# A change to a kernel

A Trainium2 kernel in raw Bass. Each change is traced through the code before it is run; then its result is given, and at the end why.

## The inputs

From the reference program:

~~~python
D_MODEL = 1024
BATCH = 1
SEQ = 256
DEPTH = 2
CTX_LEN = 256
GRID_W = 64
EPS = 1e-6
A_HEADS = 4
A_QK = 128
A_V = 256
A_WIDTH = A_HEADS * A_V
A_CHUNK = 64
F_BIAS_LO = 3.0
F_BIAS_HI = 6.0
B_HEADS = 8
B_QK = 64
B_V = 128
B_WIDTH = B_HEADS * B_V
B_QBLOCK = 128
ROPE_AXIS_DIM = B_QK // 2
ROPE_THETA = 10000.0
C_GROUPS = 4
C_GROUP_DIM = 256
C_WIDTH = C_GROUPS * C_GROUP_DIM
N_BRANCH = 3
COL_SIZES = (
    A_HEADS * A_QK, A_HEADS * A_QK, A_WIDTH, 4 * A_HEADS, A_WIDTH, A_WIDTH,
    B_HEADS * 2 * B_QK, B_HEADS * 2 * B_QK, B_WIDTH, B_WIDTH,
    C_WIDTH, C_WIDTH,
    N_BRANCH * D_MODEL,
)
D_IN = 2 * A_HEADS * A_QK + 3 * A_WIDTH + 4 * A_HEADS + 4 * B_HEADS * B_QK + 2 * B_WIDTH + 2 * C_WIDTH + N_BRANCH * D_MODEL
HEAD_DIM = 64
MEM_LEN = 256
Q_BLOCK = 128
NEG = -1e30
A_HEADS_2 = 8
A_KV_HEADS = 2
B_KV_HEADS = 2
B_WINDOW = 128
C_HEADS = 8
C_Q_RANK = 256
C_KV_RANK = 128
C_NOPE = 64
C_ROPE = 32
C_V = 64
D_HEADS = 8
D_WIN_R = 8
D_WIN_C = 16
X_HEADS = 4
def setup_inputs(seed=0):
    out = dict(first_inputs(seed))
    for name, value in second_inputs(seed + 1).items():
        if name != "x":
            out[name + "_2"] = value
    return out
def setup_inputs(seed=0):
    import zlib
    import numpy as np
    out = dict(_drawn_inputs(seed))
    spreads = {}
    factors = {'norm_w': 7.103,
     'a_norm_w': 8.0,
     'q_norm_w': 8.0,
     'k_norm_w': 8.0,
     'lambda_q1': 6.69,
     'lambda_k1': 5.162,
     'lambda_q2': 5.05,
     'lambda_k2': 6.487,
     'subln_w': 8.0,
     'g_mix_2': 3.146,
     'g_qa_2': 8.0,
     'g_ka_2': 8.0,
     'sink_b_2': 64.0,
     'g_cq_2': 8.0,
     'g_ckv_2': 8.0,
     'rpb_d_2': 4.803,
     'g_xq_2': 7.324,
     'g_mem_2': 4.435,
     'g_ffn_2': 3.16}
    for name, (base, spread) in spreads.items():
        noise = np.random.default_rng([zlib.crc32(name.encode()), seed]).standard_normal(out[name].shape)
        drawn = base * np.exp(spread * noise) if base else spread * noise
        out[name] = jnp.asarray(drawn.astype(out[name].dtype))
    for name, factor in factors.items():
        out[name] = (out[name] * factor).astype(out[name].dtype)
    return out
~~~

## The kernel

This version passes the check below. Parts that the changes do not touch are left out, as marked.

~~~python
import math
from contextlib import ExitStack
import numpy as np
import concourse.bass as bass
from concourse import mybir
F32 = mybir.dt.float32
F32R = mybir.dt.float32r
I32 = mybir.dt.int32
ALU = mybir.AluOpType
ACT = mybir.ActivationFunctionType
AX = mybir.AxisListType.X
EPS = 1e-6
# ... lines 13 to 22 left out
def plan_units():
    us = []
    def add(tag, parts, k0=0, kn=8, kind="conv"):
# ... lines 26 to 47 left out
    for l in range(2):
# ... lines 49 to 51 left out
        qk = lambda h: add("a_qk", [("w_in", l, r(128 * h, 128 * h + 128)),
# ... lines 53 to 143 left out
    def mark(self, *events, by=1):
        self.n += by
        for event in events:
            self.at[event] = self.n
        return self.sem, by
# ... lines 149 to 154 left out
    def wait_ge(self, signal, *events):
        if not self.real:
            return
        v = max(signal.at[event] for event in events)
        if self.seen.get(signal.name, 0) < v:
            self.seen[signal.name] = v
            self.x.wait_ge(signal.sem, v)
    def wait_own(self, signal):
        if self.real and signal.n and self.seen.get(signal.name, 0) < signal.n:
            self.seen[signal.name] = signal.n
            self.x.wait_ge(signal.sem, signal.n)
def program(nc, wpk, xin, memt, vec, tabs, tabs2, rpb, out):
    units = plan_units()
    place, seen_tags = {}, {}
    for u, (tag, kind, *_) in enumerate(units):
        place[tag, seen_tags.setdefault(tag, 0)] = u
# ... lines 171 to 178 left out
    with ctx:
        def sb(name, shape, dt=F32):
            return ctx.enter_context(nc.sbuf_tensor(name, shape, dt))
        def signal(name):
            return Signal(name, ctx.enter_context(nc.semaphore(name)))
        PS = ctx.enter_context(nc.psum_tensor("PS", [128, 8, 512], F32))
        X = sb("X", [128, 8, 512])
        HY = sb("HY", [128, 2, 8192], F32R)
        Y = sb("Y", [128, 8, 512])
# ... lines 188 to 192 left out
        TM = sb("TM", [128, 10 * 1024])
        TMG = sb("TMG", [128, 1536])
        rows = sb("rows", [128, 512])
        wtab = sb("wtab", [128, 512])
        colC = sb("colC", [128, 64])
        colS = sb("colS", [128, 64])
# ... lines 199 to 205 left out
        pe_step = signal("pe_step")
        hi_split = signal("hi_split")
        act_step = signal("act_step")
        lo_split = signal("lo_split")
        dve_step = signal("dve_step")
# ... lines 211 to 213 left out
        consts_in, rest_in, x_in, mem_in, memory_out, neg_out, bias_out, bias_in, result_out = (
# ... lines 215 to 221 left out
        ident, o1024, o64, o128, o256, one = (tab(n) for n in (128, 1, 2, 1, 4, 4))
        CS = tab(1536).rearrange("p (t c) -> p t c", t=2)
        rope1 = tab(512).rearrange("p (t c) -> p t c", t=2)
        perm1, mf, mb = tab(128), tab(128), tab(128)
# ... lines 226 to 230 left out
        def tm(off, shape):
            n = int(np.prod(shape))
            v = TM[:, off:off + n]
            if len(shape) == 2:
                v = v.rearrange("p (a b) -> p a b", a=shape[0])
            elif len(shape) == 3:
                v = v.rearrange("p (a b c) -> p a b c", a=shape[0], b=shape[1])
            return v
        def bank(b):
            return PS[:, b]
# ... lines 241 to 245 left out
        Yf = Y[:].rearrange("p k t -> p (k t)")
# ... lines 247 to 279 left out
        mem_sq = TMG[:, 512:1536].rearrange("p (a t) -> p a t", a=4)
# ... lines 281 to 285 left out
        BB = Y[:].rearrange("p (q a) (h r k) -> p q (a h) r k", q=2, h=2, r=4)
        def lay(l):
# ... lines 288 to 294 stand in the diff
        dirs = (slice(0, 4), slice(32, 36))
# ... lines 296 to 321 stand in the diff
        b_v = [tm(4608 + 1024 * i, [4, 2, 128]) for i in range(2)]
        b_z = [tm(6656 + 1024 * i, [4, 2, 128]) for i in range(2)]
        b_wt = [tm(8704 + 512 * i, [512]) for i in range(2)]
        b_yt = [x.rearrange("p (i c) -> p i c", i=4) for x in (tm(9728, [512]), TMG[:, 1024:1536])]
        b_p = TMG[:, 0:1024].rearrange("p (m k) -> p m k", m=2)
# ... lines 327 to 334 left out
        def b_chunk(l, n):
            p, c = divmod(n, B_PER[l])
            i0 = 2 * l
# ... lines 338 to 416 left out
        def written(s, n_heads):
            last = n_heads // 2
# ... lines 419 to 438 left out
        def tensor_program(P):
            free = {}
            def mm(o, l, r, start=True, stop=True):
                return P.x.matmul(o, l, r, start=start, stop=stop)
            def turned(o, i):
                p = i.shape[0]
                return P.x.transpose(o, i, ident[0:p, 0:p])
# ... lines 446 to 488 left out
            def spread(b, y, n, g, at_, *events):
                m = 128 // g
                for i in range(n // 128):
                    c = y[:, at_ + g * i:at_ + g * i + g]
                    for q in range(g):
                        t = mm(bank(b)[m * q:m * q + m, 128 * i:128 * i + 128], c[:, q:q + 1].to_broadcast([128, m]), ident)
                t.then_inc(*pe_step.mark(*events))
            def ada_unit(q):
# ... lines 497 to 500 left out
                    P.wait_ge(*row_copied(q - 1))
                elif q >= 2:
# ... lines 503 to 509 stand in the diff
                w = unit_view(first_slots[early[u]] if u in early else raw[:, ring_slot(u)], u)
                for k in range(8):
                    j = 32 * (k % 4)
                    t = mm(bank(ada_bank(q))[j:j + 32, 0:256], scv[:, k], w[:, k, 0:256], k < 4, k >= 4)
                t.then_inc(*pe_step.mark(("ada_row", q), ("unit", u)))
            def ada_turn(q):
# ... lines 516 to 518 left out
                if 15 <= q < 21:
                    P.wait_ge(*free[6])
# ... lines 521 to 524 left out
            def lam(l):
# ... lines 526 to 528 left out
                mm(bank(6)[:, 0:2], one[0:64, 0:1].to_broadcast([64, 128]), small[0:64, 0:2]).then_inc(*pe_step.mark(("lam", l)))
# ... lines 530 to 566 left out
            def branch_a(l):
                t0, N = lay(l)
                i0 = t0 // 128
# ... lines 570 to 577 left out
                def first_units(lag):
                    ug, uq = place["gate", l], place["a_qk", 4 * l]
                    if l:
                        keep(6, 2)
                    for k in range(8 + lag):
                        if k < 8:
                            chunk(bank(2), ug, 0, k, 0, 512, ("gate", l), ("unit", ug))
                        if k == lag and l == 0:
                            P.wait_ge(act_step, ("mem_v", 1))
# ... lines 587 to 596 stand in the diff
                    u = place["a_v", 4 * l + h]
                    o = a_v_bank(l, h, b)
                    if o == b:
                        P.wait_ge(act_step, (("a_q", "a_k")[b], l, h))
                    for i in range(2):
                        proj_k(bank(o)[:, 256 * i:256 * i + 256], u, H, ready, 8, 128 * (2 * b + i), ("a_v", l, h, b),
# ... lines 603 to 609 left out
                    v_half(0, b)
                def columns():
# ... lines 612 to 618 stand in the diff
                if l == 0:
                    columns()
                def o_gate(h):
                    u = place["a_o", 4 * l + h]
                    for c in range(2):
                        P.wait_ge(act_step, ("a_v", l, h, c))
                        proj_t(bank(c)[:, 0:N], u, 128 * c, 128, H, ready, 0, 8, t0, N, ("a_o", l, h, c), *([("unit", u)] if c else []))
                o_gate(0)
# ... lines 627 to 666 stand in the diff
            def outputs_turned(l, h):
                i0 = 2 * l
                P.wait_ge(act_step, ("a_hn", l, h))
                for c in range(2):
                    for i in range(i0, 4):
                        t = turned(bank(4 + c)[:, 128 * (i - i0):128 * (i - i0) + 128], a_h[:, i, 128 * c:128 * c + 128])
                    t.then_inc(*pe_step.mark(("a_yt", l, h, c)))
            def h_ready(l):
                return lambda k: (dve_step, ("H", l, k))
            def merge(l, br, last):
                t0, N = lay(l)
                def gate(u, c, j, *events):
                    if j >= 2:
                        P.wait_ge(act_step, ("m_gate", l, br, j - 2))
                    elif br == "a":
                        P.wait_ge(dve_step, ("a_z", l, 3, j))
                    else:
                        P.wait_ge(act_step, ("c_z", l, 3, j))
                    proj_t(bank(j % 2)[:, 0:N], u, c, 128, H, h_ready(l), 0, 8, t0, N, ("m_gate", l, br, j), *events)
                def value(u, c, j, *events):
# ... lines 687 to 693 stand in the diff
                    proj_t(bank(2 + j % 2)[:, 0:N], u, c, 128, YB, lambda k: ((dve_step if br == "a" else pool_step), ("YB", l, br, k)), 0, 8, t0, N,
                           ("m_value", l, br, j), *events)
                for j in range(8):
                    u = place["m_" + br, 8 * l + j]
                    if j == 0 and br == "a":
                        gate(u, 0, 0)
                        gate(u, 128, 1, ("unit", u))
                        last(3)
# ... lines 702 to 777 left out
            def slot_b(l, n):
                t0, N = lay(l)
                if pg := B_OUT[l].get(n):
                    P.wait_ge(dve_step, ("b_yo", l, *pg))
                    P.wait_ge(*free[6])
# ... lines 783 to 805 left out
                if pj := B_VALUES[l].get(n):
# ... lines 807 to 812 left out
                    for kb in range(nk // 128):
                        t = mm(bank(5)[:, 128 * i:128 * i + 128], b_wt[pj[1] % 2][:, 128 * kb:128 * kb + 128], b_v[pj[0] % 2][:, kb, a],
                               kb == 0, kb == nk // 128 - 1)
                    t.then_inc(*pe_step.mark(("b_pv", l, *pj)))
# ... lines 817 to 823 stand in the diff
                    keep(3, 5)
                P.wait_ge(*free[6])
                if l == 0:
                    for t_ in range(2):
                        for c, cols in enumerate((ident, perm1)):
                            mm(bank(6)[:, 128 * c + 64 * t_:128 * c + 64 * t_ + 64], rope1[0:64, c, 128 * t_:128 * t_ + 128],
# ... lines 830 to 835 left out
                for n in range(B_BASE[l]):
# ... lines 837 to 839 left out
                    if (a := B_QK[l].get(n % B_PER[l])) is not None:
                        for c, x in enumerate("qk"):
                            P.wait_ge(pool_step, ("b_ready", l, p, x, 1))
                            P.wait_ge(*free[6 + c])
# ... lines 844 to 848 left out
                    if half == 0:
                        if kind == "k":
                            P.wait_ge(*free[b])
# ... lines 852 to 1003 left out
            def heads(stage, n_heads, qf, kf, vf, ofun, first_s, first_t, ofree, need, between=None):
# ... lines 1005 to 1022 left out
                def denominators(p):
# ... lines 1024 to 1026 left out
                    for qt in range(2):
                        for h in (2 * p, 2 * p + 1):
# ... lines 1029 to 1031 left out
                            if qt:
                                t.then_inc(*pe_step.mark((stage, "den", h)))
# ... lines 1034 to 1041 left out
                def turns(p):
                    for h in (2 * p, 2 * p + 1):
                        P.wait_ge(act_step, (stage, "exp", h))
                        P.wait_ge(act_step, (stage, "wt", h - 2)) if p else first_t(h)
                        for kb in range(2):
                            for qt in range(2):
                                t = turned(bank(4 + h % 2)[:, 256 * kb + 128 * qt:256 * kb + 128 * qt + 128],
                                           SM[h % 4][:, qt, 128 * kb:128 * kb + 128])
                        t.then_inc(*pe_step.mark((stage, "wt", h)))
# ... lines 1051 to 1166 left out
            def latent_attention():
# ... lines 1168 to 1185 left out
                for i in range(4):
# ... lines 1187 to 1196 left out
                    if i == 1:
                        P.wait_ge(dve_step, "kr")
                        mm(bank(7)[64:96, 0:256], permc[64:96, 64:96], kr[64:96, 0]).then_inc(*pe_step.mark("kr_rot"))
# ... lines 1200 to 1372 left out
        def scalar_program(A):
            def act(o, i, f, *events, **kw):
                return A.x.activation(o, i, f, **kw).then_inc(*act_step.mark(*events))
# ... lines 1376 to 1398 left out
            def used(tag, j):
                convert(unit_after(place[tag, j]))
            def row(q):
                A.wait_ge(pe_step, ("ada_row", q))
# ... lines 1403 to 1415 left out
            def lam(l):
                if l:
                    A.wait_ge(dve_step, ("lam", l - 1))
                A.wait_ge(pe_step, ("lam", l))
                act(small[:, 2:4], bank(6)[:, 0:2], ACT.Exp, ("lam", l))
# ... lines 1421 to 1429 stand in the diff
                def v_half(h, b):
                    A.wait_ge(projected, ("a_v", l, h, b))
                    if h:
                        A.wait_ge(pe_step, ("a_out", l, h - 1, 3))
                    act(a_v[:, 2 * b:2 * b + 2, 0:256], v2(a_v_bank(l, h, b)), ACT.Copy, ("a_v", l, h, b))
                    if b:
                        used("a_v", 4 * l + h)
                A.wait_ge(projected, ("gate", l))
# ... lines 1438 to 1444 stand in the diff
                A.wait_own(act_step)
                act(a_g[:, 0], a_gt, ACT.Abs)
                A.wait_own(act_step)
                act(a_g[:, 0], a_g[:, 0], ACT.Exp, scale=-1.0)
# ... lines 1449 to 1455 stand in the diff
                    A.wait_ge(dve_step, ("a_cc", l))
                    for d in range(2):
                        act(a_cm[:, 4 * d:4 * d + 4, :], bank(7 - d)[:, 16:32].rearrange("p (j h) -> p j h", h=4), ACT.Exp,
                            ("a_cm", l), scale=-1.0)
# ... lines 1460 to 1464 left out
                def o_gate(h):
                    for c in range(2):
                        A.wait_ge(projected, ("a_o", l, h, c))
                        if h:
                            A.wait_ge(dve_step, ("a_y", l, h - 1, 1))
                        act(a_g[:, c, 0:N], bank(c)[:, 0:N], ACT.Tanh, ("a_o", l, h, c), scale=0.5)
# ... lines 1471 to 1513 stand in the diff
                    if l:
                        A.wait_ge(mem_in, "all")
                        if h >= 2:
                            A.wait_ge(dve_step, ("gmem", "squares", h - 1))
                        act(g_sq if h else g_sum, MT[:, 2 * h:2 * h + 2], ACT.Square, ("gmem", "square", h))
# ... lines 1519 to 1524 left out
            def merge(l, br, last):
# ... lines 1526 to 1537 left out
                def merged(ks):
# ... lines 1539 to 1577 left out
            def slot_b(l, n, chunk=None):
# ... lines 1579 to 1594 left out
                if pj := B_SCORES[l].get(n):
# ... lines 1596 to 1601 left out
                    for m in range(2):
                        act(b_p[:, m, 0:nk], bank(2 + m)[:, 0:nk], ACT.Exp, ("b_exp", l, *pj), bias=colS[:, 34 + m:35 + m],
                            scale=0.125, accum_out=colS[:, 36 + m:37 + m])
# ... lines 1605 to 1614 left out
            def chunk_b(l, n):
                p, kind, t_ = b_chunk(l, n)
                i = t_ // 2
                if t_ % 2:
                    A.wait_ge(projected, ("b_" + kind, l, p, t_))
                    src = bank(b_bank(l, kind, i))
                    if kind in "qk":
# ... lines 1622 to 1624 left out
                        else:
                            A.wait_ge(dve_step, ("YB", l, "a", 6))
                            A.wait_ge(pe_step, ("a_yt", l, 3, 1))
# ... lines 1628 to 1652 left out
            def branch_c(l):
# ... lines 1654 to 1667 left out
                def last(g):
# ... lines 1669 to 1761 left out
            def heads(stage, n_heads, masked, scale, sink, between):
                def first(h):
# ... lines 1764 to 1767 left out
                    for qt in range(2):
                        act(P_[:, qt], s[:, qt], ACT.Exp, (stage, "exp", h), bias=nb[:, qt:qt + 1],
                            scale=1.0 if masked(h) else scale(h, qt), accum_out=sm_[:, qt:qt + 1])
# ... lines 1771 to 1907 left out
            def second_block(l):
# ... lines 1909 to 1914 left out
                def queries(j):
                    A.wait_ge(projected, ("xq", l, j))
                    act(Q[:, 2 * j:2 * j + 2], v2(j), ACT.Copy, ("xq", l, j))
# ... lines 1918 to 1972 left out
            for k in range(8):
                A.wait_ge(x_in, "all")
# ... lines 1975 to 2015 left out
        def vector_program(D):
            def tt(o, a, b, op, *events):
                return D.x.tensor_tensor(o, a, b, op).then_inc(*dve_step.mark(*events))
            def ts(o, a, x1, x2, op0, op1, *events):
                if op1 is None:
                    return D.x.tensor_scalar(o, a, x1, None, op0).then_inc(*dve_step.mark(*events))
                return D.x.tensor_scalar(o, a, x1, x2, op0, op1).then_inc(*dve_step.mark(*events))
            def stt(o, a, s, b, op0, op1, *events):
                return D.x.scalar_tensor_tensor(out=o, in0=a, scalar=s, in1=b, op0=op0, op1=op1).then_inc(*dve_step.mark(*events))
            def cp(o, i, *events):
                return D.x.tensor_copy(o, i).then_inc(*dve_step.mark(*events))
# ... lines 2027 to 2034 left out
            def used(tag, j):
                convert(unit_after(place[tag, j]))
# ... lines 2037 to 2095 left out
            def ada_row(q):
                D.wait_ge(pe_step, ("ada_row", q))
# ... lines 2098 to 2107 left out
            def normalised(k):
                D.wait_ge(act_step, ("rs", 0))
                if k >= 4:
                    D.wait_ge(pe_step, ("ada_row", 0))
# ... lines 2112 to 2141 left out
            def branch_a(l):
                t0, N = lay(l)
                i0 = t0 // 128
# ... lines 2145 to 2153 left out
                D.x.memset(a_z[:, 1], 0.0).then_inc(*dve_step.mark())
# ... lines 2155 to 2166 left out
                if l == 0:
                    used("a_qk", 0)
                if l:
                    used_part("a_v", 4, 0)
                else:
                    used("a_v", 0)
                D.wait_ge(pe_step, ("a_cols", l))
                for d in range(2):
# ... lines 2175 to 2203 stand in the diff
                    D.wait_own(dve_step)
# ... lines 2205 to 2223 stand in the diff
                    root(colS[:, 28 + i0:32], colS[:, 20 + i0:24], colS[:, 24 + i0:28], ("a_root", l, h), eps=64 * EPS)
                    if h < 3:
                        used("a_qk", 4 * l + h + 1)
                        outputs(l, h)
                        if l == 0:
                            used("a_v", h + 1)
# ... lines 2230 to 2236 left out
            def outputs(l, h):
                t0, N = lay(l)
                for c in range(2):
                    D.wait_ge(pe_step, ("a_yt", l, h, c))
# ... lines 2241 to 2245 left out
            def merge(l, br):
                t0, N = lay(l)
                def value(j):
# ... lines 2249 to 2251 left out
                    if br == "a":
                        if l == 0 and j == 0:
                            D.wait_ge(neg_out, "all")
# ... lines 2255 to 2257 left out
                def merged(ks):
                    for k in ks:
                        D.wait_ge(act_step, ("merged", l, k))
# ... lines 2261 to 2312 left out
            def slot_b(l, n, chunk=None, unit=()):
                t0, N = lay(l)
                st = colS
                def shares(p, j):
                    nk, i = b_tile(l, j)[2], 36 + 4 * (b_group(l, p, j // 4) % 2) + j % 4
                    D.wait_ge(act_step, ("b_exp", l, p, j))
                    D.x.reciprocal(st[:, 38:39], st[:, 37:38]).then_inc(*dve_step.mark())
# ... lines 2320 to 2326 left out
                if pj := B_SCORES[l].get(n):
                    a, t_, nk = b_tile(l, pj[1])
                    D.wait_ge(pe_step, ("b_s", l, *pj))
                    D.x.reduce_max(st[:, 32:34], PS[:, 2:4, 0:nk], AX).then_inc(*dve_step.mark())
# ... lines 2331 to 2352 left out
            def chunk_b(l, n):
                p, kind, t_ = b_chunk(l, n)
                i, i0 = t_ // 2, l
                if t_ % 2:
                    src = bank(b_bank(l, kind, i))
# ... lines 2358 to 2494 left out
            def heads(stage, n_heads, scale, mask, sink, between=None):
                def first(h):
# ... lines 2497 to 2500 left out
                    src, sc_ = Sv, scale(h)
                    if mask(h) is not None:
# ... lines 2503 to 2505 left out
                        src, sc_ = P_, 1.0
                        D.wait_own(dve_step)
                    D.x.reduce_max(mx, src, AX).then_inc(*dve_step.mark())
# ... lines 2509 to 2520 left out
                def share(h):
# ... lines 2522 to 2528 left out
                    if h >= 4:
                        D.wait_ge(pe_step, (stage, "den", h - 4))
                    D.x.reciprocal(rc, sm_).then_inc(*dve_step.mark((stage, "rc", h)))
                def normed_out(i):
                    h = last_head(stage, i)
                    D.wait_ge(pe_step, (stage, "pv", h))
                    D.wait_ge(act_step, (stage, "den", i))
# ... lines 2536 to 2578 left out
            def resid(stage, tag, base, n_units, cols, name):
# ... lines 2580 to 2585 left out
                def squares_of(a, z):
                    for k in range(a, z):
                        squared(name, k)
# ... lines 2589 to 2674 left out
            def latent_attention():
# ... lines 2676 to 2683 left out
                D.x.reciprocal(eps8[:, 0:2], invsq).then_inc(*dve_step.mark())
# ... lines 2685 to 2726 left out
                D.wait_ge(bias_in, "all")
# ... lines 2728 to 2733 left out
            def second_block(l):
                if l == 0:
# ... lines 2736 to 2740 left out
                    D.x.reciprocal(invsq, invsq).then_inc(*dve_step.mark())
# ... lines 2742 to 2759 left out
                def scaled(j):
                    D.wait_ge(act_step, ("gu_low", l, j))
                    if j >= 4:
                        D.wait_ge(pool_step, ("mid", l, j - 4))
                    tt(g_of(j), gu_banks(j)[:, :, 0:256], low_sums[j % 2], ALU.add, ("gu_sum", l, j))
                    D.wait_ge(act_step, ("rs", f"gffn{l}"))
                    D.wait_own(dve_step)
                    tt(g_of(j), g_of(j), rs2x2, ALU.mult, ("gu_in", l, j))
# ... lines 2768 to 2839 left out
            D.wait_ge(act_step, ("scaled", 7))
            for k in range(0, 8, 2):
                tt(n_x[:, k:k + 2], X2[:, k:k + 2], bank(6)[:, 0:256].unsqueeze(1).to_broadcast([128, 2, 256]), ALU.mult, ("out", k + 1))
        def pool_program(G):
            def tt(o, a, b, op, *events):
                return G.x.tensor_tensor(o, a, b, op).then_inc(*pool_step.mark(*events))
# ... lines 2846 to 2862 left out
            def branch_b(l):
                G.wait_ge(rest_in, "all")
# ... lines 2865 to 2947 left out
            G.wait_ge(act_step, ("ada_row", NADA - 1))
# ... lines 2949 to 2957 left out
        def sync_program(S):
# ... lines 2959 to 2973 left out
            def bias(i):
                if i < 8:
                    S.x.dma_start(bass.AP(tensor=scratch.tensor, offset=scratch.offset + 8 * 4096 + 64 * i,
                                          ap=[[4097, 49], [512, 8], [1, 16]]),
                                  bass.AP(tensor=rpb.tensor, offset=rpb.offset + (i + 3) * 31 + 7,
                                          ap=[[0, 49], [465, 8], [1, 16]])).then_inc(*bias_out.mark("all", by=16))
# ... lines 2980 to 2987 left out
            S.x.dma_start(ident, tabs[:, 0:128]).then_inc(*consts_in.mark("first", by=16))
            S.x.dma_start(MEM, memt.rearrange("(k p) t -> p k t", p=128)).then_inc(*mem_in.mark("head", by=16))
            for u in range(len(units)):
                load(u)
                if u == place["mem_k", 1]:
                    S.x.dma_start(X[:], xin.rearrange("(k p) t -> p k t", p=128)).then_inc(*x_in.mark("all", by=16))
                if u == place["a_v", 0]:
# ... lines 2995 to 2997 left out
                    S.x.dma_start(memory_d, MEM).then_inc(*memory_out.mark("all", by=16))
                    S.wait_ge(memory_out, "all")
                    S.x.dma_start(T[:, 140:140 + NT1 - 768], tabs[:, 768:NT1]).then_inc(*rest_in.mark("all", by=16))
# ... lines 3001 to 3004 left out
                if u in bias_after:
                    S.wait_ge(neg_out, "all")
                    bias(bias_after.index(u))
                if u == place["a_qk", 5]:
                    S.wait_ge(dve_step, ("H", 1, 7))
                    S.x.dma_start(MT, memt.rearrange("(k p) t -> p k t", p=128)).then_inc(*mem_in.mark("all", by=16))
# ... lines 3011 to 3016 left out
                if u == place["ab_out", 1]:
                    S.wait_ge(dve_step, ("merged", 1, 7))
                    S.wait_ge(act_step, ("merged", 1, 7))
                    S.wait_ge(bias_out, "all")
                    for qt in range(2):
                        for i in range(2):
                            rr = 2 * qt + i
                            S.x.dma_start(BB[64 * i:64 * i + 64, qt], scratch[:, :, 4 - rr:8 - rr, :]).then_inc(*bias_in.mark("all", by=16))
            for k in range(0, 8, 2):
                S.wait_ge(dve_step, ("out", k + 1))
                S.x.dma_start(out.rearrange("(k p) t -> p k t", p=128)[:, k:k + 2], n_x[:, k:k + 2]).then_inc(*result_out.mark("all", by=16))
            S.wait_ge(result_out, "all")
# ... lines 3029 to 3090 left out
        P = np.zeros((128, 128))
# ... lines 3092 to 3115 left out
def kernel(**inputs):
# ... lines 3117 to 3121 left out
    for at, src in ((0, 0), (32, 8), (64, 4), (96, 12)):
        wg[:, :, at:at + 4] = ins["w_in"][:, :, 2048 + src:2052 + src]
        bif[:, at:at + 4] = ins["b_if"][:, src:src + 4]
    rows = []
# ... lines 3126 to 3129 left out
    src = dict(ins, w_gate=wg, w_out_ab_p=ins["w_out_ab_2"][:, rows])
# ... lines 3131 to 3175 left out
~~~

## The check

Each version is built for the chip and then run in the instruction-level simulator with its race detector on. The run must end, and the outputs must be finite and agree with the reference within bounds. A version can fail by a data race, a semaphore race, a deadlock, NaN or inf, wrong values, a read of memory that it has not written, or a refusal by the build. The simulator fills memory that was never written with NaN and refuses most reads of bytes that still belong to an earlier tile.

## Change 1, to the kernel above

~~~diff
--- before.py
+++ after.py
@@ -288,7 +288,7 @@
             t0 = 0 if l == 0 else 256
             return t0, 512 - t0
         GROUPS = ((0, 0), (1, 256))
-        a_qk, a_v, a_f, a_b = tm(0, [2, 512]), tm(1024, [4, 257]), tm(2052, [4, 512]), tm(4100, [4, 512])
+        a_qk, a_v, a_f, a_b = tm(0, [2, 512]), tm(1024, [4, 256]), tm(2052, [4, 512]), tm(4100, [4, 512])
         a_dirs = (a_f, a_b)
         a_g, a_z, a_h, a_rr = tm(6148, [2, 512]), tm(7172, [2, 512]), tm(8196, [4, 256]), tm(8196, [2, 512])
         a_gt, a_junk = TMG[:, 0:512], TMG[:, 512:768]
@@ -296,26 +296,31 @@
         a_i = [a_gt[p] for p in dirs]
         a_fg = [a_z[p, 0] for p in dirs]
         a_zero = [a_z[p, 1] for p in dirs]
-        a_r = [rows[p] for p in dirs]
+        a_c = [rows[p] for p in dirs]
         a_m = [a_g[p, 0] for p in dirs]
-        a_c = [a_rr[p, 1] for p in dirs]
+        a_r = [a_rr[p, 1] for p in dirs]
         a_bs = [a_rr[p, 0] for p in dirs]
         a_cc = colC[:, 0:32]
         a_cm = colC[:, 32:64].rearrange("p (j h) -> p j h", h=4)
-        a_spans = ({0: ((128, 512),), 1: ((256, 512),), 2: ((384, 512),), 3: ()},
-                   {0: ((256, 512),), 1: ((0, 128), (256, 512)), 2: (), 3: ((256, 384),)})
-        a_valid = ({0: ((0, 512),), 1: ((128, 512),), 2: ((256, 512),), 3: ((384, 512),)},
-                   {0: ((0, 128), (256, 512)), 1: ((0, 512),), 2: ((256, 384),), 3: ((256, 512),)})
-        a_keys = ([[0], [0, 1], [0, 1, 2], [0, 1, 2, 3]], [[0, 1], [1], [0, 1, 2, 3], [0, 1, 3]])
-        def a_banks(l, i):
-            b = 2 + 2 * ((i - 2 * l) % 3)
-            return PS[:, b:b + 2]
+        a_spans = ({0: (), 1: ((0, 128),), 2: ((0, 256),), 3: ((0, 384),)},
+                   {0: ((128, 256),), 1: (), 2: ((0, 256), (384, 512)), 3: ((0, 256),)})
+        a_valid = ({i: (0, 128 * i + 128) for i in range(4)}, {0: (0, 256), 1: (128, 256), 2: (0, 512), 3: (0, 512)})
+        a_masks = (mb, mf)
+        a_diagonals = [TM[:, o:o + 2560].rearrange("p (i c) -> p i c", c=640)[:, :, 0:128] for o in (2052, 4100)]
+        a_w = (a_b[:, 0, 0:256], a_f[:, 1, 0:256], a_b[:, 2], a_f[:, 3])
+        a_den = colS[:, 8:16].rearrange("p (d i) -> p d i", d=2)
+        def a_keys(i):
+            return 256 if i < 2 else 512
+        def a_turn_bank(i):
+            return bank(4)[:, 256 * i:256 * i + 256] if i < 2 else bank(4 + i)
+        def a_wt(i):
+            return Yf[:, 512 * i:512 * i + a_keys(i)]
+        def a_out_bank(i):
+            return bank(2 + i // 2)[:, 256 * (i % 2):256 * (i % 2) + 256]
         def a_v_bank(l, h, b):
             return 4 if l and h == b == 0 else b
-        def a_col(d, j, h):
-            return a_cc[:, 16 * d + 4 * j + h:16 * d + 4 * j + h + 1]
-        def a_lo(j, t0):
-            return max(t0, 256 if j >= 2 else 0)
+        def a_col(d, i, h):
+            return a_cc[:, 16 * d + 4 * i + h:16 * d + 4 * i + h + 1]
         b_qn = [tm(1024 * c, [4, 256]) for c in range(2)]
         b_m2 = tm(2048, [2, 256])
         b_qt = [tm(2560 + 1024 * a, [2, 512]) for a in range(2)]
@@ -503,7 +508,7 @@
                     P.wait_ge(*row_copied(q - 2))
                 if q == 8:
                     P.wait_ge(*row_copied(7))
-                    P.wait_ge(dve_step, ("a_h", 0, 3, 3))
+                    P.wait_ge(act_step, ("a_wt", 0, 3, 3))
                 if q >= 16:
                     P.wait_ge(*free[7])
                     free[7] = row_copied(q)
@@ -587,10 +592,12 @@
                         if k >= lag:
                             chunk(bank(0)[:, 0:N], uq, 0, k - lag, t0, N, ("a_q", l, 0))
                             chunk(bank(1), uq, 128, k - lag, 0, 512, ("a_k", l, 0), ("unit", uq))
-                def qk_unit(h):
+                def queries(h):
                     u = place["a_qk", 4 * l + h]
                     P.wait_ge(dve_step, ("a_z", l, h - 1, 0))
                     proj_t(bank(0)[:, 0:N], u, 0, 128, H, ready, 0, 8, t0, N, ("a_q", l, h))
+                def keys(h):
+                    u = place["a_qk", 4 * l + h]
                     P.wait_ge(dve_step, ("a_z", l, h - 1, 1))
                     proj_t(bank(1), u, 128, 128, H, ready, 0, 8, 0, 512, ("a_k", l, h), ("unit", u))
                 def v_half(h, b):
@@ -612,7 +619,7 @@
                     P.wait_ge(dve_step, ("a_rc", l))
                     for d in range(2):
                         for j in range(4):
-                            for q, src in enumerate((a_c[d], a_m[d])):
+                            for q, src in enumerate((a_r[d], a_m[d])):
                                 t = P.x.transpose(bank(7 - d)[:, 16 * q + 4 * j:16 * q + 4 * j + 4], src[:, 128 * j:128 * j + 128],
                                                   ident[dirs[d], dirs[d]])
                     t.then_inc(*pe_step.mark(("a_cols", l)))
@@ -627,40 +634,59 @@
                 if l:
                     keep(5, 4)
                     columns()
+                def turns(h):
+                    for i in range(i0, 4):
+                        P.wait_ge(dve_step, ("a_w", l, h, i))
+                        for k in range(0, a_keys(i), 128):
+                            t = turned(a_turn_bank(i)[:, k:k + 128], a_w[i][:, k:k + 128])
+                        t.then_inc(*pe_step.mark(("a_turned", l, h, i)))
+                def outs(h):
+                    P.wait_ge(act_step, ("a_v", l, h, 1))
+                    for i in range(i0, 4):
+                        P.wait_ge(act_step, ("a_wt", l, h, i))
+                        last = a_keys(i) // 128 - 1
+                        for j in range(last + 1):
+                            t = mm(a_out_bank(i), a_wt(i)[:, 128 * j:128 * j + 128], a_v[:, j], j == 0, j == last)
+                        t.then_inc(*pe_step.mark(("a_out", l, h, i)))
                 for h in range(4):
                     if h:
-                        P.wait_ge(dve_step, ("a_h", l, h - 1, 3))
+                        P.wait_ge(act_step, ("a_hn", l, h - 1))
                     for d in range(2):
-                        t = mm(bank(2 + d)[:, t0:512], ident[dirs[d], 32 * d + h:32 * d + h + 1].to_broadcast([4, 128]), a_r[d][:, t0:512])
+                        t = mm(bank(2 + d), ident[dirs[d], 32 * d + h:32 * d + h + 1].to_broadcast([4, 128]), a_c[d])
                     t.then_inc(*pe_step.mark(("a_pick", l, h)))
                     P.wait_ge(act_step, ("a_k", l, h))
                     if h:
                         P.wait_ge(dve_step, ("a_y", l, h - 1, 1))
                     else:
                         P.wait_ge(act_step, ("a_cm", l))
-                    for j in range(4):
-                        lo = a_lo(j, t0)
-                        mm(bank(4 + j)[:, lo:512], a_qk[:, 1, 128 * j:128 * j + 128], a_qk[:, 0, lo:512]).then_inc(
-                            *pe_step.mark(("a_s", l, h, j)))
+                    for i in range(i0, 4):
+                        n = a_keys(i)
+                        mm(bank(4 + i)[:, 0:n], a_qk[:, 0, 128 * i:128 * i + 128], a_qk[:, 1, 0:n]).then_inc(
+                            *pe_step.mark(("a_s", l, h, i)))
                     if h:
                         o_gate(h)
                     u = place["a_z", 4 * l + h]
                     for c in range(2):
                         P.wait_ge(act_step, ("a_o", l, h, c))
                         proj_t(bank(c)[:, 0:N], u, 128 * c, 128, H, ready, 0, 8, t0, N, ("a_z", l, h, c), *([("unit", u)] if c else []))
-                    P.wait_ge(dve_step, ("a_at", l, h))
-                    P.wait_ge(act_step, ("a_exp", l, h))
-                    P.wait_ge(act_step, ("a_v", l, h, 1))
-                    for i in range(i0, 4):
-                        if i - i0 == 3:
-                            P.wait_ge(dve_step, ("a_h", l, h, i0))
-                        for d in range(2):
-                            js = a_keys[d][i]
-                            for j in js:
-                                t = mm(a_banks(l, i)[:, d, 0:257], a_dirs[d][:, j, 128 * i:128 * i + 128], a_v[:, j], j == js[0], j == js[-1])
-                        t.then_inc(*pe_step.mark(("a_out", l, h, i)))
+                        if h and c == 0:
+                            turns(h)
+                    if h:
+                        outs(h)
+                        if h < 3:
+                            queries(h + 1)
+                            keys(h + 1)
+                    elif l == 0:
+                        turns(0)
+                        queries(1)
+                        outs(0)
+                        keys(1)
+                    else:
+                        queries(1)
+                        turns(0)
+                        keys(1)
+                        outs(0)
                     if h < 3:
-                        qk_unit(h + 1)
                         v_half(h + 1, 0)
                         outputs_turned(l, h)
                         v_half(h + 1, 1)
@@ -687,7 +713,7 @@
                     if j >= 2:
                         P.wait_ge(dve_step, ("m_value", l, br, j - 2))
                     elif br == "a":
-                        P.wait_ge(dve_step, ("a_h", l, 3, 3))
+                        P.wait_ge(act_step, ("a_hn", l, 3))
                     else:
                         P.wait_ge(act_step, ("c_uc", l, 3, 0))
                         P.wait_ge(dve_step, ("c_uc", l, 3, 1))
@@ -817,7 +843,7 @@
             def branch_b(l):
                 t0, N = lay(l)
                 free[6] = (dve_step, ("ada", 14)) if l == 0 else (dve_step, ("mem", 7))
-                free[7] = (dve_step, ("ada_row", 15)) if l == 0 else (dve_step, ("a_h", l, 3, 3))
+                free[7] = (dve_step, ("ada_row", 15)) if l == 0 else (act_step, ("a_wt", l, 3, 3))
                 P.wait_ge(rest_in, "all")
                 P.wait_ge(dve_step, ("a_y", l, 3, 1))
                 if l == 0:
@@ -1421,9 +1447,10 @@
             def branch_a(l):
                 t0, N = lay(l)
                 act(small[:, 57:58], one[:, 0:1], ACT.Ln)
-                def qk(h):
+                def queries(h):
                     A.wait_ge(projected, ("a_q", l, h))
                     act(a_qk[:, 0, t0:512], bank(0)[:, 0:N], ACT.Copy, ("a_q", l, h))
+                def keys(h):
                     A.wait_ge(projected, ("a_k", l, h))
                     act(a_qk[:, 1], bank(1), ACT.Copy, ("a_k", l, h), scale=128.0 ** -0.5)
                     used("a_qk", 4 * l + h)
@@ -1438,7 +1465,8 @@
                 if l:
                     A.wait_ge(pool_step, ("m_sum", l - 1, "c", 7))
                     used("gate", l)
-                    qk(0)
+                    queries(0)
+                    keys(0)
                 act(a_gt, bank(2), ACT.Identity, ("a_gt", l), bias=vcol(f"bif{l}"))
                 if l == 0:
                     used("gate", l)
@@ -1449,7 +1477,8 @@
                 A.wait_own(act_step)
                 act(a_g[:, 0], a_g[:, 0], ACT.Ln, ("a_ln", l), bias=1.0)
                 if l == 0:
-                    qk(0)
+                    queries(0)
+                    keys(0)
                 v_half(0, 0)
                 v_half(0, 1)
                 def columns():
@@ -1471,43 +1500,72 @@
                 if l:
                     columns()
                 o_gate(0)
+                def turned_weights(h):
+                    if l:
+                        A.wait_ge(dve_step, ("merged", l - 1, 7))
+                    else:
+                        A.wait_ge(neg_out, "all")
+                    for i in range(t0 // 128, 4):
+                        A.wait_ge(pe_step, ("a_turned", l, h, i))
+                        if h:
+                            A.wait_ge(pe_step, ("a_out", l, h - 1, i))
+                        act(a_wt(i), a_turn_bank(i), ACT.Copy, ("a_wt", l, h, i))
+                def squares_of(h):
+                    for i in range(t0 // 128, 4):
+                        A.wait_ge(pe_step, ("a_out", l, h, i))
+                        act(a_junk, a_out_bank(i), ACT.Square, ("a_sq", l, h), scale=0.5, accum_out=colS[:, 24 + i:25 + i])
+                def scaled(h):
+                    A.wait_ge(dve_step, ("a_root", l, h))
+                    if h:
+                        A.wait_ge(pe_step, ("a_yt", l, h - 1, 1))
+                    for i in range(t0 // 128, 4):
+                        act(a_h[:, i], a_out_bank(i), ACT.Copy, ("a_hn", l, h), scale=colS[:, 28 + i:29 + i])
                 for h in range(4):
+                    if h == 0:
+                        used("a_o", 4 * l)
                     A.wait_ge(pe_step, ("a_pick", l, h))
                     A.wait_ge(dve_step, ("a_cc", l))
                     if h:
-                        A.wait_ge(pe_step, ("a_out", l, h - 1, 3))
+                        A.wait_ge(pe_step, ("a_turned", l, h - 1, 3))
                     for d in range(2):
                         A.wait_ge(dve_step, ("a_diag", l, h, d))
-                        for j in range(4):
-                            for a, z in a_spans[d][j]:
-                                a = max(a, t0)
-                                if z > a:
-                                    act(a_dirs[d][:, j, a:z], bank(2 + d)[:, a:z], ACT.Exp, ("a_ex", l, h, d, j), bias=a_col(d, j, h))
-                        for j in range(t0 // 128, 4):
-                            a0 = 128 * j
-                            act(a_dirs[d][:, j, a0:a0 + 128], a_dirs[d][:, j, a0:a0 + 128], ACT.Exp, ("a_ex", l, h, d, j), ("a_exp", l, h))
+                        for i in range(t0 // 128, 4):
+                            for a, z in a_spans[d][i]:
+                                act(a_dirs[d][:, i, a:z], bank(2 + d)[:, a:z], ACT.Exp, ("a_ex", l, h, d, i), bias=a_col(d, i, h))
+                        x = a_diagonals[d][:, t0 // 128:4]
+                        act(x, x, ACT.Exp, *[("a_ex", l, h, d, i) for i in range(t0 // 128, 4)])
                     if h:
                         o_gate(h)
-                    used("a_o", 4 * l + h)
+                        used("a_o", 4 * l + h)
                     for c in range(2):
                         A.wait_ge(projected, ("a_z", l, h, c))
                         if h:
                             A.wait_ge(dve_step, ("YB", l, "a", 2 * h - 2))
                         act(a_z[:, c, 0:N], bank(c)[:, 0:N], ACT.Tanh, ("a_zt", l, h, c), scale=0.5)
-                    used("a_z", 4 * l + h)
-                    for i in range(t0 // 128, 4):
-                        A.wait_ge(dve_step, ("a_rd", l, h, i))
-                        if h:
-                            A.wait_ge(pe_step, ("a_yt", l, h - 1, 1))
-                        act(a_h[:, i], a_banks(l, i)[:, 0, 0:256], ACT.Copy, ("a_hf", l, h, i), scale=colS[:, 8 + 2 * i:9 + 2 * i])
-                        A.wait_ge(dve_step, ("a_h", l, h, i))
-                        A.wait_own(act_step)
-                        act(a_junk, a_h[:, i], ACT.Square, ("a_sq", l, h), scale=0.5, accum_out=colS[:, 24 + i:25 + i])
-                    A.wait_ge(dve_step, ("a_root", l, h))
-                    for i in range(t0 // 128, 4):
-                        act(a_h[:, i], a_h[:, i], ACT.Copy, ("a_hn", l, h), scale=colS[:, 28 + i:29 + i])
+                        if h and c == 0:
+                            turned_weights(h)
+                    if h:
+                        used("a_z", 4 * l + h)
+                        squares_of(h)
+                        scaled(h)
+                        if h < 3:
+                            queries(h + 1)
+                            keys(h + 1)
+                    elif l == 0:
+                        turned_weights(0)
+                        used("a_z", 0)
+                        queries(1)
+                        squares_of(0)
+                        scaled(0)
+                        keys(1)
+                    else:
+                        used("a_z", 4)
+                        queries(1)
+                        turned_weights(0)
+                        keys(1)
+                        squares_of(0)
+                        scaled(0)
                     if h < 3:
-                        qk(h + 1)
                         v_half(h + 1, 0)
                         outputs_high(l, h)
                         v_half(h + 1, 1)
@@ -2175,29 +2233,47 @@
                     cp(a_cc[:, 16 * d:16 * d + 16], bank(7 - d)[:, 0:16], ("a_cc", l))
                 D.wait_ge(rest_in, "all")
                 D.wait_own(dve_step)
-                D.x.memset(a_v[:, :, 256:257], 1.0).then_inc(*dve_step.mark())
+                D.x.memset(a_b[:, 3, 256:384], 0.0).then_inc(*dve_step.mark())
                 for h in range(4):
                     if h:
-                        D.wait_ge(pe_step, ("a_out", l, h - 1, 3))
+                        D.wait_ge(pe_step, ("a_turned", l, h - 1, 3))
                     D.wait_ge(pe_step, ("a_pick", l, h))
                     for d in range(2):
-                        for j in range(i0, 4):
-                            a0 = 128 * j
-                            stt(a_dirs[d][:, j, a0:a0 + 128], bank(2 + d)[:, a0:a0 + 128], a_col(d, j, h), (mf, mb)[d],
+                        for i in range(i0, 4):
+                            a0 = 128 * i
+                            stt(a_dirs[d][:, i, a0:a0 + 128], bank(2 + d)[:, a0:a0 + 128], a_col(d, i, h), a_masks[d],
                                 ALU.add, ALU.add, ("a_diag", l, h, d))
                     if l and h:
                         used("a_v", 4 + h)
                     elif l:
                         used_part("a_v", 4, 1)
-                    for j in range(4):
-                        D.wait_ge(pe_step, ("a_s", l, h, j))
-                        for d in range(2):
-                            for a, z in a_valid[d][j]:
-                                a = max(a, t0)
-                                if z > a:
-                                    D.wait_ge(act_step, ("a_ex", l, h, d, j))
-                                    tt(a_dirs[d][:, j, a:z], bank(4 + j)[:, a:z], a_dirs[d][:, j, a:z], ALU.mult, ("a_at", l, h))
-                    used("a_o", 4 * l + h)
+                    if h == 0:
+                        used("a_o", 4 * l)
+                    for d in range(2):
+                        for i in range(i0, 4):
+                            a, z = a_valid[d][i]
+                            D.wait_ge(pe_step, ("a_s", l, h, i))
+                            D.wait_ge(act_step, ("a_ex", l, h, d, i))
+                            D.x.tensor_tensor_reduce(out=a_dirs[d][:, i, a:z], in0=bank(4 + i)[:, a:z], in1=a_dirs[d][:, i, a:z], scale=1.0,
+                                                     scalar=0.0, op0=ALU.mult, op1=ALU.add, accum_out=a_den[:, d, i:i + 1]).then_inc(*dve_step.mark())
+                    den = a_den[:, :, i0:4]
+                    D.wait_own(dve_step)
+                    stt(den, den, -1.0, den, ALU.mult, ALU.max)
+                    D.wait_own(dve_step)
+                    tt(den, den, a_cm.rearrange("p (d i) h -> p d i h", d=2)[:, :, i0:4, h], ALU.max)
+                    D.wait_own(dve_step)
+                    D.x.reciprocal(den, den).then_inc(*dve_step.mark())
+                    D.wait_own(dve_step)
+                    for i in range(i0, 4):
+                        d = 1 - i % 2
+                        ts(a_w[i], a_w[i], a_den[:, d, i:i + 1], None, ALU.mult, None)
+                    D.wait_own(dve_step)
+                    for i in range(i0, 4):
+                        d = i % 2
+                        a, z = a_valid[d][i]
+                        stt(a_w[i][:, a:z], a_dirs[d][:, i, a:z], a_den[:, d, i:i + 1], a_w[i][:, a:z], ALU.mult, ALU.add, ("a_w", l, h, i))
+                    if h:
+                        used("a_o", 4 * l + h)
                     for c in range(2):
                         D.wait_ge(act_step, ("a_zt", l, h, c))
                         stt(a_z[:, c, 0:N], a_z[:, c, 0:N], 1.0, bank(c)[:, 0:N], ALU.add, ALU.mult, ("a_z", l, h, c))
@@ -2205,19 +2281,6 @@
                     stt(a_g[:, :, 0:N], a_g[:, :, 0:N], 1.0, a_z[:, :, 0:N], ALU.add, ALU.mult)
                     if l:
                         used("a_z", 4 * l + h)
-                    for i in range(i0, 4):
-                        den = colS[:, 8 + 2 * i:10 + 2 * i]
-                        D.wait_ge(pe_step, ("a_out", l, h, i))
-                        cp(den, a_banks(l, i)[:, :, 256])
-                        D.wait_own(dve_step)
-                        stt(den, den, -1.0, den, ALU.mult, ALU.max)
-                        D.wait_own(dve_step)
-                        tt(den, den, a_cm.rearrange("p (d i) h -> p d i h", d=2)[:, :, i, h], ALU.max)
-                        D.wait_own(dve_step)
-                        D.x.reciprocal(den, den).then_inc(*dve_step.mark(("a_rd", l, h, i)))
-                        D.wait_ge(act_step, ("a_hf", l, h, i))
-                        D.wait_own(dve_step)
-                        stt(a_h[:, i], a_banks(l, i)[:, 1, 0:256], den[:, 1:2], a_h[:, i], ALU.mult, ALU.add, ("a_h", l, h, i))
                     if l == 0:
                         used("a_z", 4 * l + h)
                     D.wait_ge(act_step, ("a_sq", l, h))
~~~

### Trace

1. Hunks in order.
- 288: `a_v` shrinks to [4, 256], TM 1024..2048.
- 296: `a_c` and `a_r` swap storage; new spans, `a_valid`, masks `(mb, mf)`, `a_diagonals`, `a_w`, `a_den` = colS 8:16, `a_turn_bank` (banks 4, 6, 7), `a_wt` in `Yf`, `a_out_bank` (banks 2, 3).
- 503, 687, 817: waits on the removed `a_h` become `a_wt` or `a_hn` on act_step.
- 587: `qk_unit` splits into `queries` and `keys`.
- 612: `columns` transposes `a_r`.
- 627: PE gains `turns` and `outs`; scores become queries × keys.
- 1421 to 1449: ACT `qk` splits.
- 1471: ACT gains `turned_weights`, `squares_of`, `scaled`; one Exp over the diagonals.
- 2175: DVE memset of `a_b[:, 3, 256:384]`, `tensor_tensor_reduce` into `a_den`, scaling into `a_w`.
- 2205: old DVE denominator block removed, with `a_rd`, `a_h`.

2. Layout. Diagonal i of `a_f` lies at 2052 + 512i + 128i = 2052 + 640i, as `c=640` gives; the `a_b` view ends at 6660, inside TM's 10240, and only columns 0:128 of each row are touched. Coverage before the reduce: `a_f` row i has span (0,128i) plus its diagonal, equal to `a_valid[0][i]`. `a_b` row 0: diagonal 0:128, span 128:256; row 1: diagonal 128:256; row 2: 0:256, diagonal 256:384, 384:512; row 3: 0:256, diagonal 384:512, and 256:384 from the memset. The reduce writes 0 × score there, so it stays 0 for later heads. Each `a_w[i]` is fully written: `a_b` row 0 0:256, `a_f` row 1 0:256, `a_b` row 2, `a_f` row 3.

3. Values. Old weight at (key j, query t): row `a_r[t]` plus column `a_c[j]`. New: row `a_c[key]` plus column `a_r[query]`, the same sum, with masks swapped for the transpose. `a_m` was indexed by query and still is. `rows` now holds `a_c`, the matmul operand, as `a_r` was. `a_w[0]`: d = 1 scales `a_b` by the backward reciprocal, then d = 0 adds `a_f[0]` over (0,128). `a_w[3]`: d = 0 first, then `a_b[3]` over (0,512). Both directions are summed with their own denominators, as before.

4. Does the memset race with `merge("a")` or earlier users of TM? It replaces a memset at the same program point behind `rest_in`; earlier TM users of layer 0's branches lie in left-out lines. The reduce reading it at h = 0 follows a wait on `a_ex`, which ACT issues after `a_diag`, a dve_step count above the memset's. Ordered.

5. DVE own hazards. The stt into diagonals at head h overwrites bytes of `a_w` read by `turns(h-1)`: `D.wait_ge(pe_step, ("a_turned", l, h - 1, 3))` closes it, and that event itself followed `a_w` h-1, 3, the last DVE write. `a_den` rewritten at head h is covered by the same chain. Each step of the `den` sequence has `wait_own`. The last loop reads `a_dirs[d]` rows written by the reduces, retired at the first `wait_own`.

6. Banks 2 and 3. Head h: PE pick writes both; DVE stt and ACT Exp read them. ACT waits `a_diag` d, whose mark is the last i, so DVE has left bank 2+d before ACT reads it. `outs(h)` writes banks 2, 3 after `a_wt` h, i, an act_step count later than all `a_ex` of head h. Question: `squares_of` reads bank 2 columns 0:256 after `a_out` i = 0 while PE writes bank 2 columns 256:512 for i = 1? ACT's order at l = 0, h = 0: `turned_weights(0)`, `used`, `queries(1)`, `squares_of(0)`. PE's order: `turns(0)`, `queries(1)`, `outs(0)`. `outs` runs i = 0: two matmuls into bank 2 0:256, marks `a_out` 0; then i = 1 waits only `a_wt` 1, long done, and issues two matmuls into bank 2 256:512. ACT waits `("a_out", l, h, 0)` only, then reads `a_out_bank(0)`. Nothing orders that read against the i = 1 matmuls in the same bank, all 128 partitions. The Trainium skill, PSUM — Partial Sum Buffer, states that a TensorE write and a ScalarE read in one bank and quadrant collide even at disjoint columns. The old code gave each i its own bank pair through `a_banks`. This is an unordered same-bank pair; it repeats for i = 2, 3 in bank 3, also at l = 1.

7. The turn banks, met earlier. `a_turn_bank(0)` is bank 4 0:256 and `a_turn_bank(1)` is bank 4 256:512. PE `turns(0)`: waits `a_w` 0, two transposes into bank 4 0:256, marks `a_turned` 0; waits `a_w` 1, two transposes into bank 4 256:512. ACT `turned_weights(0)` at i = 0 waits `neg_out` and `("a_turned", l, h, 0)`, then copies bank 4 0:256. PE's i = 1 waits for no ACT event, and ACT's i = 0 waits for no later PE event. The ACT read of bank 4 and the PE write to bank 4 are unordered on the first head of layer 0. At l = 1, i runs 2, 3 on banks 6 and 7, which do not share.

8. Turns against the scores. `turns` overwrites banks 4, 6, 7 read by the reduces; `a_w` i comes after all reduces and `wait_own`. The next scores wait `a_k` h+1, which on ACT follows `turned_weights(h)` in every branch, and `a_y` h-1 for banks 4, 5. `outputs_turned` waits `a_hn`, later than `a_wt`. Closed.

9. Removed waits. Pick h waits `a_hn` h-1, the last read of banks 2, 3. `a_h` aliases `a_rr`, read by the `columns` transposes; `scaled` follows `a_out`, a later PE count. `a_wt` rewritten at head h waits `a_out` h-1, i. `a_qk` queries at h+1 wait the projection, issued after scores h on PE. Other users of `Y` before `turned_weights` are guarded by `neg_out` or `merged`; the remaining writers are in left-out lines. `a_junk` is written by consecutive Squares without `wait_own`, where the old loop had `A.wait_own` before each; a same-engine write-after-write on TMG 512:768 is a further candidate.

10. Deadlock. h ≥ 1: PE `turns(h)` needs `a_w`; DVE reaches it before `used("a_o")`, needing only `a_s` and `a_ex`. ACT `turned_weights` follows `a_zt` c = 0; PE's c = 1 follows `turns` and needs only `a_o`. `outs` needs `a_wt`, issued before ACT's c = 1. `root` waits `a_sq`, after `a_out`; DVE's `a_z` c = 1 needs `a_zt` c = 1, issued before `squares_of`. No cycle appears in the printed lines; `convert` is left out.

11. Operands. The reduce has one PSUM input; ACT reads PSUM and writes fp32 SBUF; matmul outputs are at most 512 columns. Nothing points to a refusal.

12. Weighing. Values, coverage and progress close. The same-bank pairs of step 7 (bank 4, layer 0, head 0) and step 6 (banks 2, 3) lack any ordering on every schedule; step 7 is met first, the `a_junk` overwrite later. The forecast is a data race, a PSUM bank conflict in bank 4 between ACT's copy and PE's transposes.

Verdict before the run: it fails with a data race (chance of passing: 30 in 100).

### Result

The version failed with a data race.

~~~text
PsumBankConflict: PSUM bank conflict (core 0): Activation READ(PS) and the earlier PE WRITE(PS) both use PSUM bank 4, partitions 0-31, and nothing orders them: the earlier instruction is PE instruction #622 and engine Activation is only synchronized with PE instructions through #620.
Prior Instruction I-1357 :  PE Matmult out=[dt.float32@PS_set+2432:[[4096, 128], [1, 128]]] in=[dt.float32@T_set:[[2572, 128], [1, 128]], dt.float32@TM_set+2692:[[10240, 128], [1, 128]]] start_tensor_calc=True stop_tensor_calc=True is_transpose=True tile_size=(128, 128) tile_position=(0, 0)  update:S[pe_step]++1
Current Instruction I-16430 : ACT Activation wait:S[pe_step]>=29 out=[dt.float32@Y_set:[[4096, 128], [1, 256]]] in=[dt.float32@PS_set+2048:[[4096, 128], [1, 256]], 0, 1, 0] func=ActivationFunctionType.Copy  update:S[act_step]++1
~~~

## Trying a fix

Step 7 found this. PS_set+2432 is bank 4 column 384: the second transpose for i = 1, from TM_set+2692. The Copy reads 2048..2304 after `a_turned` 0 alone, so PE #622 is unordered. Each reader can await its bank's last writer, and so can step 6's Squares.

~~~diff
--- before.py
+++ after.py
@@ -1507,5 +1507,5 @@
                         A.wait_ge(neg_out, "all")
                     for i in range(t0 // 128, 4):
-                        A.wait_ge(pe_step, ("a_turned", l, h, i))
+                        A.wait_ge(pe_step, ("a_turned", l, h, max(i, 1)))
                         if h:
                             A.wait_ge(pe_step, ("a_out", l, h - 1, i))
@@ -1513,5 +1513,5 @@
                 def squares_of(h):
                     for i in range(t0 // 128, 4):
-                        A.wait_ge(pe_step, ("a_out", l, h, i))
+                        A.wait_ge(pe_step, ("a_out", l, h, i | 1))
                         act(a_junk, a_out_bank(i), ACT.Square, ("a_sq", l, h), scale=0.5, accum_out=colS[:, 24 + i:25 + i])
                 def scaled(h):
~~~

Copies from bank 4 now follow both turned blocks, and each Square follows both output blocks of its bank. PE's turns need no ACT copy, and `outs` needs only `a_wt`, issued before the Squares, so no cycle arises. No storage or count changes. The remaining risks are step 9's overlapping `a_junk` writes and a reuse of `Y`, `colS` or a bank in left-out lines. The printed orders otherwise close, so a pass is favoured. Chance of passing: 80 in 100.

The patched version failed with a data race.

~~~text
RaceCondition: Single-core race (core 0)
WRITE(TMG) without proper synchronization with prior op WRITE(TMG) which is Activation instruction #109, but this WRITE is only synchronized with Activation instructions through #103.
Prior Instruction I-16442 : ACT Activation wait:S[pe_step]>=34 out=[dt.float32@TMG_set+512:[[1536, 128], [1, 256]], dt.float32@colS_set+24:[[64, 128], [1, 1]]] in=[dt.float32@PS_set+1024:[[4096, 128], [1, 256]], 0, 0.5, 0] func=ActivationFunctionType.Square  update:S[act_step]++1
Current Instruction I-16443 : ACT Activation out=[dt.float32@TMG_set+512:[[1536, 128], [1, 256]], dt.float32@colS_set+25:[[64, 128], [1, 1]]] in=[dt.float32@PS_set+1280:[[4096, 128], [1, 256]], 0, 0.5, 0] func=ActivationFunctionType.Square  update:S[act_step]++1
~~~

### A second try, on top of the first

The bank conflict is gone, and the overlap that step 9 named now shows. Both ACT Squares write TMG_set+512, 256 columns wide, which is `a_junk`; their sums go to colS_set+24 and +25, so they are i = 0 and i = 1 of layer 0, head 0. The second writes over ACT #109, while ACT has synchronised with itself only through #103. Its wait for `a_out` 1 was already made by the first Square, so `i | 1` adds none. The change dropped the `A.wait_own(act_step)` that stood before each Square. It also ordered the reuse of `a_junk`, beside the read of `a_h`. A repair has to retire the former Square first. Restoring that line in `squares_of` serves every i, head and layer; separate junk areas would need more storage.

~~~diff
--- before.py
+++ after.py
@@ -1514,4 +1514,5 @@
                     for i in range(t0 // 128, 4):
                         A.wait_ge(pe_step, ("a_out", l, h, i | 1))
+                        A.wait_own(act_step)
                         act(a_junk, a_out_bank(i), ACT.Square, ("a_sq", l, h), scale=0.5, accum_out=colS[:, 24 + i:25 + i])
                 def scaled(h):
~~~

Each Square now waits for every earlier counted ACT instruction, so `a_junk` is rewritten only after the previous write has landed. Those instructions precede it on ACT and need nothing from it, so no deadlock follows. The scaled copies write separate rows, `a_wt` is guarded by `a_out`, and the DVE reuse of `a_den` has `wait_own`. Later heads, layer 1 and left-out uses of `Y` or TM remain the risk, since the run stopped at head 0. Chance of passing: 80 in 100.

The patched version passed the check.

The pass confirms that the bank waits and the restored `A.wait_own(act_step)` together satisfy the check; it was not run on a chip. The bank 2 and 3 wait, `i | 1`, was never tested alone. The bank waits cure the bank conflict, giving up the overlap of ACT's read of one half of a bank with PE's write of the other half. The restored `A.wait_own(act_step)` only satisfies the check, as far as the printed lines show. "Separate junk areas would need more storage" is false: each `a_h[:, i]` is free until `scaled` fills it. "A repair has to retire the former Square first" is false for the same reason. In the first try, "`outs` needs only `a_wt`" is false: it also waits for `("a_v", l, h, 1)`, which ACT issues before `a_wt` of that head, so the absence of a cycle still holds.

## Why change 1 failed

The Trainium skill, PSUM — Partial Sum Buffer, decides the first fault: a TensorE write and a ScalarE read in one bank and quadrant collide even at disjoint columns, raising `PSUM_COLLISION` and corrupting reads. A chip is harmed whenever the two overlap in time (not run). Before the change there were no turned weights, and `a_banks` with the wait on `a_h` kept the output reads apart.

The second fault rests on the check's rule that two ScalarE writes to the same bytes need a wait or an explicit drain between them. No printed line reads `a_junk`, so no wrong value is shown to follow.

The trace in hindsight. Step 7 decided the first fault. Step 9's `a_junk` candidate was confirmed by the run of the first try.

Step 6 is false in "gave each i its own bank pair": at l = 0 `a_banks` gives 2, 4, 6, 2, and i = 3 was protected by `P.wait_ge(dve_step, ("a_h", l, h, i0))`. Step 10 is false in "needing only `a_s` and `a_ex`": DVE also waits `a_turned` and `a_pick`, and at l = 1 runs `used("a_v", 4 + h)`. Step 8 has a wrong index in "`a_y` h-1": the scores of head h+1, which wait `a_k` h+1, wait `a_y` of head h.

The bank 2 and 3 pair was never reported by a run, since the first try mended it together with bank 4; the patched version orders it. Steps 3, 4, 9 and 10 rested partly on left-out lines.

To carry over. When a change packs two outputs into column halves of one PSUM bank, check that the read of the first half is ordered against the PE's write to the second, either by waiting for that write or by holding it back until the read is done, since an event for the first half alone does neither. When it drops a wait on the engine's own semaphore, check which scratch writes that wait also ordered.
